# A change to a kernel

A Trainium2 kernel in raw Bass. Each change is traced through the code before it is run; then its result is given, and at the end why.

## The inputs

From the reference program:

~~~python
D_MODEL = 1024
BATCH = 1
SEQ = 256
DEPTH = 1
D_MIX = D_MODEL
ATTN_WIDTH = D_MIX // 2
HGRN_WIDTH = D_MIX - ATTN_WIDTH
ATTN_HEAD_DIM = 64
N_Q_HEADS = ATTN_WIDTH // ATTN_HEAD_DIM
N_KV_HEADS = 2
KV_WIDTH = N_KV_HEADS * ATTN_HEAD_DIM
WINDOW = 128
ATTN_BLOCK = 128
HGRN_HEAD_DIM = 128
N_HGRN_HEADS = HGRN_WIDTH // HGRN_HEAD_DIM
HGRN_CHUNK = 64
N_EXPERTS = 32
TOP_K = 4
D_EXPERT = D_MODEL
SWIGLU_LIMIT = 7.0
SWIGLU_ALPHA = 1.702
LN_EPS = 1e-5
RMS_EPS = 1e-6
DEEPNORM_ALPHA = (2.0 * DEPTH) ** 0.25
DEEPNORM_BETA = (8.0 * DEPTH) ** -0.25
IN_WIDTHS = (ATTN_WIDTH, KV_WIDTH, KV_WIDTH, HGRN_WIDTH, HGRN_WIDTH, HGRN_WIDTH, HGRN_WIDTH, HGRN_WIDTH)
IN_COLS = sum(IN_WIDTHS)
IN_SPLITS = tuple(int(c) for c in np.cumsum(IN_WIDTHS)[:-1])
kernel_name = 'hymba_swa_hgrn2_moe_encoder'
_drawn_inputs = setup_inputs
def setup_inputs(seed: int = 0) -> dict:
    key = jax.random.key(seed)
    ks = jax.random.split(key, 20)
    f32 = jnp.float32
    nrm = lambda k, shape, sc: jax.random.normal(k, shape, f32) * sc
    col_scale = jnp.concatenate([
        jnp.full((w,), sc, f32) for w, sc in zip(
            IN_WIDTHS, (1.0, 1.0, DEEPNORM_BETA, 1.0, DEEPNORM_BETA, 1.0, 1.0, 1.0))])
    return {
        'x': nrm(ks[0], (BATCH, SEQ, D_MODEL), 1.0),
        'emb_ln_g': 1.0 + nrm(ks[1], (D_MODEL,), 0.02),
        'emb_ln_b': nrm(ks[2], (D_MODEL,), 0.02),
        'w_in': nrm(ks[3], (DEPTH, D_MODEL, IN_COLS), D_MODEL ** -0.5) * col_scale,
        'attn_sink': nrm(ks[4], (DEPTH, N_Q_HEADS), 0.5),
        'hgrn_lb_logits': nrm(ks[5], (2, DEPTH + 1, HGRN_WIDTH), 0.1),
        'hgrn_norm_g': 1.0 + nrm(ks[6], (DEPTH, HGRN_WIDTH), 0.02),
        'w_out': nrm(ks[7], (DEPTH, D_MIX, D_MODEL), D_MIX ** -0.5 * DEEPNORM_BETA),
        'ln1_g': 1.0 + nrm(ks[8], (DEPTH, D_MODEL), 0.02),
        'ln1_b': nrm(ks[9], (DEPTH, D_MODEL), 0.02),
        'w_router': nrm(ks[10], (DEPTH, D_MODEL, N_EXPERTS), D_MODEL ** -0.5),
        'b_router': nrm(ks[11], (DEPTH, N_EXPERTS), 0.01),
        'w_up': nrm(ks[12], (DEPTH, N_EXPERTS, D_MODEL, 2 * D_EXPERT), D_MODEL ** -0.5),
        'b_up': nrm(ks[13], (DEPTH, N_EXPERTS, 2 * D_EXPERT), 0.01),
        'w_down': nrm(ks[14], (DEPTH, N_EXPERTS, D_EXPERT, D_MODEL), D_EXPERT ** -0.5 * DEEPNORM_BETA),
        'b_down': nrm(ks[15], (DEPTH, N_EXPERTS, D_MODEL), 0.01),
        'ln2_g': 1.0 + nrm(ks[16], (DEPTH, D_MODEL), 0.02),
        'ln2_b': nrm(ks[17], (DEPTH, D_MODEL), 0.02),
    }
def setup_inputs(seed=0):
    import zlib
    import numpy as np
    out = dict(_drawn_inputs(seed))
    spreads = {}
    factors = {'attn_sink': 4.59,
     'hgrn_norm_g': 4.64,
     'b_router': 2.935,
     'b_up': 8.0,
     'b_down': 8.0,
     'ln2_g': 2.864,
     'ln2_b': 2.874}
    for name, (base, spread) in spreads.items():
        noise = np.random.default_rng([zlib.crc32(name.encode()), seed]).standard_normal(out[name].shape)
        drawn = base * np.exp(spread * noise) if base else spread * noise
        out[name] = __import__('jax').numpy.asarray(drawn.astype(out[name].dtype))
    for name, factor in factors.items():
        out[name] = (out[name] * factor).astype(out[name].dtype)
    return out
~~~

## The kernel

This version passes the check below. Parts that the changes do not touch are left out, as marked.

~~~python
from contextlib import ExitStack
# ... lines 2 to 8 stand in the diff
ACT = mybir.ActivationFunctionType
AX_X = mybir.AxisListType.X
P = 128
TOPK = 4
WINDOW = 128
HG_CHUNK = 64
# ... lines 15 to 19 left out
SLOTS = 64
def counted(eng, sem):
    state = {"n": 0}
    def tick(ins):
        state["n"] += 1
        ins.then_inc(sem, 1)
    def settle():
        eng.wait_ge(sem, state["n"])
    def link(ins):
        tick(ins)
        settle()
    return link, tick, settle, state
def encoder_layer(nc, x, emb_ln_g, emb_ln_b, w_in, attn_sink, hgrn_lb_logits, hgrn_norm_g, w_out,
                  ln1_g, ln1_b, w_router, b_router, w_up, b_up, w_down, b_down, ln2_g, ln2_b, out):
    D = x.shape[2]
    KT = D // P
    TT = x.shape[1] // P
    TOK = TT * P
    NE = w_router.shape[2]
    FF = w_down.shape[2]
# ... lines 40 to 45 left out
    NPASS = NE + TOK * TOPK // (SLOTS + 1) + 1
    NPASS += NPASS % 2
    UPC, DNC = KT, KT // 2
    CHUNKS = UPC + DNC
    CW = 2 * FF
    A0, K0, Q0 = 0, HQ * DH, HQ * DH + 2 * NG * DH
    GROUPS = [("qa", A0, HQ * DH), ("kv", K0, 2 * NG * DH), ("zf0", Q0 + 2 * HW, HW), ("zf1", Q0 + 3 * HW, HW),
              ("qh", Q0, HW), ("ih", Q0 + HW, HW), ("zg", Q0 + 4 * HW, HW)]
# ... lines 54 to 72 stand in the diff
            return half[:, i, :]
        hg = [dict(k=wide(8 + d * 8), C=wide(9 + d * 8), A=wide(10 + d * 8), Dl=wide(11 + d * 8),
# ... lines 75 to 78 left out
        state = ring[:, 2, :].rearrange("p (d i n) -> p d i n", d=2, i=2)
        state3 = ring[:, 3, 0:1024].rearrange("p (d n) -> p d n", d=2)
# ... lines 81 to 90 stand in the diff
        route = hT[:, :, :].rearrange("p k n -> p (k n)")
        hot = route[:, 0:2 * TT * TOPK * NE].rearrange("p (m t j e) -> p m t j e", m=2, t=TT, j=TOPK)
        pick = route[:, 512:512 + TT * SLOTS].rearrange("p (t n) -> p t n", t=TT)
        gpick = route[:, 640:640 + TT * 2 * SLOTS].rearrange("p (t n) -> p t n", t=TT)
# ... lines 95 to 106 stand in the diff
        cat = catm[:, :].rearrange("p (t n) -> p t n", t=TT)
        mixa = sb("mixa", [P, 4 * NH * TOK])
# ... lines 109 to 113 left out
        SIDE = CHUNKS - len(side)
        va = sb("va", [P, TT, P])
        ident = sb("ident", [P, P])
# ... lines 117 to 130 left out
        embT = sb("embT", [P, 2, KT])
# ... lines 132 to 155 left out
        esel = sb("esel", [P, NPASS])
# ... lines 157 to 166 stand in the diff
                 "kpT_ready aT_ready S_ready chunk_used picked put_ps gath_done xg_ready xT_ps actT_ps "
                 "scat_done scat_read put_ready xT_ready actT_ready y_ready glu_ready sig_ready act_ready "
                 "acc_ready stored dve_step act_step pool_step tail_step").split()
        s = {n: sem(n) for n in names}
        win_in = [sem(f"win_in{i}") for i in range(WBUF)]
        proj_read = [sem(f"proj_read{i}") for i in range(len(GROUPS))]
        job_read = [sem(f"job_read{i}") for i in range(4)]
        chunk_in = [sem(f"chunk_in{i}") for i in range(CHUNKS)]
# ... lines 175 to 193 left out
        def job_is_done(eng, j):
            eng.wait_ge(s["job_done"], J[j] + 1)
        def job_is_read(eng, j):
            eng.wait_ge(job_read[J[j] % 4], J[j] // 4 + 1)
        def job_bank(j):
            return bank[J[j] % 4]
        def read(ins, j):
            ins.then_inc(job_read[J[j] % 4], 1)
# ... lines 202 to 205 left out
        def a_of(d):
# ... lines 207 to 218 stand in the diff
            return proj_bank(name, c)[:, :].rearrange("p (h n) -> p h n", h=2)
        def chunk_of(d, i):
            return i if d == 0 else NC - 1 - i
# ... lines 222 to 228 stand in the diff
        def load_chunk(sp, e, c, aside=False):
            dst = side[c - SIDE] if aside else ring[:, c, :]
# ... lines 231 to 245 stand in the diff
                    for i, v in enumerate((emb_ln_g, emb_ln_b)):
                        sp.dma_start(lnp[:, i, :], v.partition_broadcast(P)).then_inc(s["emb_in"], 16)
# ... lines 248 to 255 stand in the diff
            sp.dma_start(lnp[:, 0, :], ln1_g[0].partition_broadcast(P)).then_inc(s["ln1_in"], 16)
            sp.dma_start(lnp[:, 1, :], ln1_b[0].partition_broadcast(P)).then_inc(s["ln1_in"], 16)
# ... lines 258 to 264 left out
            sp.wait_ge(s["job_done"], J["o", 1, 0] + 1)
# ... lines 266 to 269 left out
            load_chunk(sp, 0, 3)
# ... lines 271 to 279 stand in the diff
            sp.wait_ge(s["x1_ready"], 2 * TT)
            sp.dma_start(lnp[:, 0, :], ln2_g[0].partition_broadcast(P)).then_inc(s["ln2_in"], 16)
            sp.dma_start(lnp[:, 1, :], ln2_b[0].partition_broadcast(P)).then_inc(s["ln2_in"], 16)
            def replaces(p, c):
                sp.wait_ge(s["chunk_used"], p * CHUNKS + c + 1)
# ... lines 285 to 300 left out
            npass = sp.value_load(plan[0:1, NPASS:NPASS + 1], min_val=NE, max_val=NPASS - 1)
# ... lines 302 to 313 left out
        def _(pool):
            link, _, _, _ = counted(pool, s["pool_step"])
            const, _, _, _ = counted(pool, s["consts"])
# ... lines 317 to 342 left out
            const(g.iota(part[:, :], pattern=[[0, 1]], base=0, channel_multiplier=1,
# ... lines 344 to 356 stand in the diff
        def _(act):
            a = nc.scalar
            link, tick, settle, _ = counted(act, s["act_step"])
            act.dma_start(rows[0:16, :], hgrn_lb_logits.rearrange("d i (h p) -> (d i h) p", p=P)).then_inc(s["rows_in"], 16)
            act.dma_start(rows[16:24, :], emb_ln_g.rearrange("(k p) -> k p", p=P)).then_inc(s["rows_in"], 16)
            act.dma_start(rows[24:32, :], emb_ln_b.rearrange("(k p) -> k p", p=P)).then_inc(s["rows_in"], 16)
# ... lines 363 to 367 left out
            def turned(kind, t, i):
                job_is_done(act, (kind, t, i))
                read(a.copy(hT[:, 4 * i:4 * i + 4, t * P:(t + 1) * P],
                            job_bank((kind, t, i))[:, :].rearrange("p (k n) -> p k n", k=4)), (kind, t, i))
            act.wait_ge(s["consts"], EPS_CONSTS)
# ... lines 373 to 392 stand in the diff
            act.dma_start(wr[:, :, :], w_router[0].rearrange("(k p) n -> p k n", p=P)).then_inc(s["par_in"], 16)
            act.dma_start(br[:, :], b_router[0].partition_broadcast(P)).then_inc(s["par_in"], 16)
# ... lines 395 to 401 left out
            def log_gate(d):
                act.wait_ge(s["logf_ready"], d + 1)
                a.activation(hg[d]["C"], hg[d]["qe"], ACT.Ln).then_inc(s["logf_in"], 1)
            def exps(d):
                act.wait_ge(s["exps_in"], 2 * d + 1)
                a.activation(hg[d]["qrel"], hg[d]["A"], ACT.Exp).then_inc(s["k_ready"], 1)
                a.activation(hg[d]["krel"], hg[d]["A"], ACT.Exp, scale=-1.0).then_inc(s["k_ready"], 1)
                act.wait_ge(s["exps_in"], 2 * d + 2)
# ... lines 410 to 425 left out
            def k_turned(d):
                job_is_done(act, ("kpT", d, TT - 1))
                for t in range(TT):
                    read(a.copy(kpt(d)[:, t, :], job_bank(("kpT", d, t))[:, :]), ("kpT", d, t))
# ... lines 430 to 447 stand in the diff
            log_gate(1)
            exps(0)
# ... lines 450 to 460 stand in the diff
            sig_out(1)
# ... lines 462 to 491 left out
            def tokens_in(p):
                act.wait_ge(s["gath_done"], p + 1)
                a.copy(xg, bank[0][:, :]).then_inc(s["xg_ready"], 1)
# ... lines 495 to 497 left out
            def expert_pass(p, last=False):
# ... lines 499 to 505 left out
                a.copy(putT[:, :], bank[2][:, 0:TOK]).then_inc(s["put_ready"], 1)
                act.wait_ge(s["actT_ps"], p + 1)
                a.copy(actT, bank[3][:, :]).then_inc(s["actT_ready"], 1)
# ... lines 509 to 522 stand in the diff
                expert_pass(p)
            expert_pass(last_pass, last=True)
# ... lines 525 to 527 left out
        def _(dve):
            v = nc.vector
            link, tick, settle, vstate = counted(dve, s["dve_step"])
# ... lines 531 to 539 left out
            for t in range(TT):
# ... lines 541 to 544 left out
                v.tensor_scalar(X[:, t, :], X[:, t, :], mv[:, t, 0:1], rstd[:, t:t + 1], ALU.subtract,
                                ALU.mult).then_inc(s["h_ready"], 1)
            dve.wait_ge(s["lb_ps"], 1)
            v.tensor_copy(embT[:, :, :], bank[7][:, 16:32].rearrange("p (m k) -> p m k", m=2)).then_inc(s["hT_params"], 1)
            tick(v.tensor_copy(lbt[:, :, :, :], bank[7][:, 0:16].rearrange("p (d i h) -> p d i h", d=2, i=2)))
            dve.wait_ge(s["hT_params"], 1)
# ... lines 551 to 576 stand in the diff
            link(v.tensor_tensor(lbs[:, :, :], lbe[:, :, 0, :], lbe[:, :, 1, :], ALU.add))
# ... lines 578 to 581 left out
            dve.wait_ge(s["emb_in"], 32)
# ... lines 583 to 591 left out
            dve.sem_inc(proj_read[GI["kv"]], 1)
            def cseq(ap):
                return ap.rearrange("p (c n) -> p c n", n=HG_CHUNK)
            def gates(d):
# ... lines 596 to 601 left out
                v.tensor_scalar(B["k"], B["qe"], -1.0, 1.0, ALU.mult, ALU.add).then_inc(s["logf_ready"], 1)
            def rescaled(d):
                B = hg[d]
                dve.wait_ge(s["logf_in"], d + 1)
                way = slice(None, None, -1) if d else slice(None)
                link(v.tensor_tensor_scan(B["C"][:, way], scanm, B["C"][:, way], 0.0, ALU.mult, ALU.add))
                last, ref = (HG_CHUNK - 1, HG_CHUNK // 2) if d == 0 else (0, HG_CHUNK - 1 - HG_CHUNK // 2)
                C3 = cseq(B["C"])
                shape = [P, NH * NC, HG_CHUNK]
                v.tensor_tensor(cseq(B["A"]), C3, C3[:, :, ref:ref + 1].broadcast_to(shape),
                                ALU.subtract).then_inc(s["exps_in"], 1)
# ... lines 613 to 619 stand in the diff
                settle()
                dve.sem_inc(proj_read[GI["qh"]], 1)
            def scaled(d):
                B = hg[d]
                dve.wait_ge(s["k_ready"], 4 * d + 4)
                last = HG_CHUNK - 1 if d == 0 else 0
                tick(v.tensor_copy(decay[:, d, :], cseq(B["qe"])[:, :, last]))
                v.tensor_tensor(B["kp"], B["kp"], B["k"], ALU.mult).then_inc(s["kpT_ready"], 1)
                v.tensor_tensor(B["qrel"], B["qrel"], qhT, ALU.mult).then_inc(s["aT_ready"], 1)
                v.tensor_tensor(B["krel"], B["krel"], B["k"], ALU.mult).then_inc(s["aT_ready"], 1)
                tick(v.memset(a_of(d), 0.0))
                settle()
                v.tensor_tensor(B["qe"], B["qe"], qhT, ALU.mult).then_inc(s["S_ready"], 1)
# ... lines 633 to 656 left out
            def mixed(b):
# ... lines 658 to 668 left out
                dve.sem_inc(job_read[J["pv", b, 0] % 4], 1)
# ... lines 670 to 676 left out
            def states(d, i):
# ... lines 678 to 681 left out
                else:
                    job_is_read(dve, ("kv", d, i - 1))
                    for h in range(NH):
                        w = slice(h * P, (h + 1) * P)
                        ins = v.scalar_tensor_tensor(out=S(d, i)[:, w], in0=S(d, i - 1)[:, w],
                                                     scalar=decay[:, d, h * NC + c:h * NC + c + 1], in1=ps[:, w],
                                                     op0=ALU.mult, op1=ALU.add)
                        if h < NH - 1:
# ... lines 690 to 704 stand in the diff
            q_in()
# ... lines 706 to 712 left out
            mixed(2)
            masked(0)
            masked(1)
            mixed(3)
            states(0, 0)
            states(1, 0)
            for t in range(TT):
                dve.wait_ge(s["zg_sig"], t + 1)
                link(v.tensor_tensor(gz[:, t, :], gz[:, t, :], proj_bank("zg", t)[:, :], ALU.mult))
                link(v.tensor_tensor(gz[:, t, :], gz[:, t, :], normg[:, :], ALU.mult))
            dve.sem_inc(proj_read[GI["zg"]], 1)
# ... lines 724 to 726 left out
            for t in range(TT):
# ... lines 728 to 735 left out
                dve.sem_inc(s["rec_cat"], 1)
                dve.sem_inc(job_read[J["o", t, 0] % 4], 1)
# ... lines 738 to 747 left out
            for t in range(TT):
# ... lines 749 to 757 left out
                for n in range(2):
# ... lines 759 to 765 left out
                    v.scalar_tensor_tensor(out=X[:, t, w], in0=X[:, t, w], scalar=rstd[:, t:t + 1],
                                           in1=lnp[:, 1, w], op0=ALU.mult, op1=ALU.add).then_inc(s["x1_ready"], 1)
# ... lines 768 to 770 left out
            dve.sem_inc(s["top_ready"], 1)
# ... lines 772 to 776 left out
            v.tensor_reduce(mask[:, :, :], hot[:, 0, :, :, :].rearrange("p t j e -> p t e j"), AX_X,
                            ALU.add).then_inc(s["mask_ready"], 1)
            dve.wait_ge(s["mask_ready"], 1)
            dve.wait_ge(s["rank_done"], 1)
            link(v.scalar_tensor_tensor(out=key[:, :, :], in0=bank[6][:, 0:TT * NE].rearrange("p (t e) -> p t e", t=TT),
                                        scalar=NOT_HERE, in1=mask[:, :, :], op0=ALU.add, op1=ALU.mult))
            v.tensor_scalar(key[:, :, :], key[:, :, :], -NOT_HERE, None, ALU.add).then_inc(s["key_ready"], 1)
# ... lines 784 to 790 stand in the diff
            for t in range(TT):
# ... lines 792 to 794 left out
            v.tensor_reduce(gate[:, :, :], hot[:, 1, :, :, :].rearrange("p t j e -> p t e j"), AX_X,
                            ALU.add).then_inc(s["gate_ready"], 1)
            link(v.tensor_copy(cnt[:, 0:1], bank[7][0:NE, 0:1]))
            for i in range(1, TOK // SLOTS):
                tick(v.tensor_scalar(cnt[:, i:i + 1], cnt[:, 0:1], float(SLOTS * i + 1), None, ALU.is_ge))
            settle()
# ... lines 801 to 807 stand in the diff
            link(v.scalar_tensor_tensor(out=dlt[:, 2, :], in0=dlt[:, 0, :], scalar=cnt[:, 4:5], in1=dlt[:, 1, :],
# ... lines 809 to 816 stand in the diff
                tick(v.tensor_scalar(acc[:, t, :], X[:, t, :], DEEP_ALPHA, None, ALU.mult))
            dve.wait_ge(s["plan_ps"], 1)
            v.tensor_copy(plan[0:1, 0:NPASS], bank[4][0:1, 0:NPASS]).then_inc(s["plan_ready"], 1)
            v.tensor_scalar(plan[0:1, NPASS:NPASS + 1], bank[4][0:1, NPASS:NPASS + 1], float(NE), None,
                            ALU.add).then_inc(s["plan_ready"], 1)
            v.tensor_scalar(plan[0:1, NPASS + 1:NPASS + 2], bank[4][0:1, NPASS:NPASS + 1], float(NE - 1), None,
                            ALU.add).then_inc(s["plan_ready"], 1)
# ... lines 824 to 826 left out
            dve.sem_inc(s["scat_read"], 1)
            done = vstate["n"]
            def scattered(p, q):
                dve.wait_ge(s["scat_done"], 4 * p + q + 1)
                w = slice((q % 2) * 512, (q % 2) * 512 + 512)
                v.tensor_tensor(acc[:, q // 2, w], acc[:, q // 2, w], bank[4 + q][:, :], ALU.add).then_inc(s["scat_read"], 1)
            def expert_pass(p, here, following, last=False):
                dve.wait_ge(s["put_ps"], p + 1)
                for t in range(TT):
                    v.tensor_scalar(gpick[:, t, :], iota_s[:, :, :].rearrange("p a n -> p (a n)"),
                                    keyp[:, t, here], gatep[:, t, here],
                                    ALU.is_equal, ALU.mult).then_inc(s["picked"], 1)
                dve.wait_ge(s["gath_done"], p + 1)
                dve.wait_ge(s["chunk_used"], p * CHUNKS + 2)
                for t in range(0 if last else TT):
                    v.tensor_scalar(pick[:, t, :], iota_s[:, 0, :], keyp[:, t, following], None,
                                    ALU.is_equal).then_inc(s["picked"], 1)
                if not last:
                    v.tensor_copy(bsel[:, :], esel[:, following].broadcast_to([P, SLOTS])).then_inc(s["picked"], 1)
                for n in range(2):
                    dve.wait_ge(s["chunk_used"], p * CHUNKS + UPC)
# ... lines 848 to 851 left out
                for n in range(2):
# ... lines 853 to 855 left out
                    v.scalar_tensor_tensor(out=lin[:, w], in0=lin[:, w], scalar=1.0, in1=glu[:, w],
                                           op0=ALU.add, op1=ALU.mult).then_inc(s["dve_step"], 1)
                    dve.wait_ge(s["dve_step"], done + 4 * p + 3 + n)
# ... lines 859 to 866 stand in the diff
                    scattered(p, q)
            dve.wait_ge(s["plan_ready"], 3)
            npass = dve.value_load(plan[0:1, NPASS:NPASS + 1], min_val=NE, max_val=NPASS - 1)
# ... lines 870 to 874 left out
            _, t3, s3, _ = counted(dve, s["tail_step"])
            dve.wait_ge(s["ln2_in"], 32)
            for t in range(TT):
                for n in range(2):
                    dve.wait_ge(s["scat_done"], 4 * npass + 2 * t + n + 1)
# ... lines 880 to 882 left out
            for t in range(TT):
# ... lines 884 to 891 left out
                for n in range(2):
                    w = slice(n * 512, n * 512 + 512)
                    v.scalar_tensor_tensor(out=acc[:, t, w], in0=acc[:, t, w], scalar=rstd[:, t:t + 1],
                                           in1=lnp[:, 1, w], op0=ALU.mult, op1=ALU.add).then_inc(s["acc_ready"], 1)
        @block.tensor
        def _(pe):
            mm = nc.tensor.matmul
            tr = nc.tensor.transpose
            pe.wait_ge(s["consts"], IDENT_CONSTS)
# ... lines 901 to 908 left out
            def project(name, half):
                u, g = UI[name, half], GI[name]
                if half == 0 and g == 1:
# ... lines 912 to 931 stand in the diff
                if name in ("zf0", "zf1", "qh", "qa"):
                    ins = products([(proj_bank(name, c)[:, side_by], tiles[c], slice(0, TOK)) for c in range(2)])
# ... lines 934 to 937 left out
                else:
                    ins = products([(proj_bank(name, t)[:, side_by], slice(0, 256), tiles[t]) for t in range(TT)],
                                   columns=False)
                ins.then_inc(s["proj_done"], 1)
            def mix_out(t, part_, n):
                if part_ == 0 and n == 0:
                    pe.wait_ge(proj_read[GI["zg" if t == 0 else "ih"]], 1)
                    pe.wait_ge(s["wout_in"], 32)
# ... lines 946 to 997 left out
            for step in STEPS:
# ... lines 999 to 1048 left out
                elif kind == "pT":
                    pe.wait_ge(s["prob_ready"], d + 1)
                    for q in range(2):
                        for kt in range(TT):
                            src = score[d % 2][:, (2 * i + q) * TOK + kt * P:(2 * i + q) * TOK + (kt + 1) * P]
# ... lines 1054 to 1099 left out
            def passes():
# ... lines 1101 to 1108 left out
                mm(bank[4][0:1, NPASS:NPASS + 1], cnt[:, 4:5], ones[0:NE, 0:1], start=True, stop=True).then_inc(s["plan_ps"], 1)
# ... lines 1110 to 1115 left out
            def gather_turned(p):
                pe.wait_ge(s["xg_ready"], p + 1)
                for i in range(4):
                    ins = tr(bank[1][:, i * P:(i + 1) * P], xg[:, i * P:(i + 1) * P], ident[:, :])
# ... lines 1120 to 1126 stand in the diff
                if c >= SIDE and isinstance(p, int) and p in (0, 2):
                    pe.wait_ge(side_in[c - SIDE], 16 if p == 0 else 32)
                    return side[c - SIDE]
                pe.wait_ge(chunk_in[c], 16 * p + 16 if c < SIDE or not isinstance(p, int) else 16)
                return ring[:, c, :]
            def hidden(p, last):
                pe.wait_ge(s["xT_ready"], p + 1)
                for k in range(KT):
                    wk = weights(p, k)
# ... lines 1136 to 1138 left out
                                     wk[:, c * FF + n * 512:c * FF + (n + 1) * 512], start=(k == 0), stop=(k == KT - 1))
                    ins.then_inc(s["chunk_used"], 1)
# ... lines 1141 to 1151 stand in the diff
                        pe.wait_ge(s["scat_read"], 4 * p + 1)
# ... lines 1153 to 1166 stand in the diff
                for t in range(TT):
                    ins = tr(bank[2][:, t * P:(t + 1) * P], gpick[:, t, :], ident[:, :])
                ins.then_inc(s["put_ps"], 1)
                if last:
# ... lines 1171 to 1177 stand in the diff
                    gather()
                else:
                    keep_warm(bank[0], 4)
                pe.wait_ge(s["actT_ready"], p + 1)
# ... lines 1182 to 1192 stand in the diff
            for t in range(TT):
# ... lines 1194 to 1196 left out
            pe.wait_ge(s["picked"], TT + 1)
            gather()
            pe.sem_inc(s["put_ps"], 1)
# ... lines 1200 to 1204 left out
            for c in range(SIDE, CHUNKS):
                pe.sem_inc(chunk_in[c], 32)
            npass = pe.value_load(plan[0:1, NPASS:NPASS + 1], min_val=NE, max_val=NPASS - 1)
            last_pass = pe.value_load(plan[0:1, NPASS + 1:NPASS + 2], min_val=NE - 1, max_val=NPASS - 2)
# ... lines 1209 to 1215 stand in the diff
        'w_router', 'b_router', 'w_up', 'b_up', 'w_down', 'b_down', 'ln2_g', 'ln2_b']
# ... lines 1217 to 1235 left out
~~~

## The check

Each version is built for the chip and then run in the instruction-level simulator with its race detector on. The run must end, and the outputs must be finite and agree with the reference within bounds. A version can fail by a data race, a semaphore race, a deadlock, NaN or inf, wrong values, a read of memory that it has not written, or a refusal by the build. The simulator fills memory that was never written with NaN and refuses most reads of bytes that still belong to an earlier tile.

## Change 1, to the kernel above

~~~diff
--- before.py
+++ after.py
@@ -2,7 +2,7 @@
 import concourse.bass as bass
 from concourse import mybir
 F32 = mybir.dt.float32
-F32R = mybir.dt.float32r
+BF16 = mybir.dt.bfloat16
 I32 = mybir.dt.int32
 U32 = mybir.dt.uint32
 ALU = mybir.AluOpType
@@ -54,19 +54,15 @@
     GI = {g[0]: n for n, g in enumerate(GROUPS)}
     UNITS = [(n, h) for n, _, w in GROUPS for h in range(w // 256)]
     UI = {u: i for i, u in enumerate(UNITS)}
-    WBUF = 3
+    WBUF = 6
     with ExitStack() as ctx:
         def sb(name, shape, dt=F32):
             return ctx.enter_context(nc.sbuf_tensor(name, shape, dt))
         def sem(name):
             return ctx.enter_context(nc.semaphore(name))
         bank = [ctx.enter_context(nc.psum_tensor(f"bank{i}", [P, 512], F32)) for i in range(8)]
-        with nc.sbuf_tensor("ring_r", [P, CHUNKS, CW], F32R) as ring_r, \
-                nc.sbuf_tensor("wbuf_r", [P, WBUF, 4096], F32R) as wbuf_r, \
-                nc.sbuf_tensor("hT_r", [P, KT, TOK], F32R) as hT_r:
-            pass
         ring = sb("ring", [P, CHUNKS, CW])
-        wbuf = sb("wbuf", [P, WBUF, 4096])
+        wbuf = sb("wbuf", [P, WBUF // 2, 4096])
         hT = sb("hT", [P, KT, TOK])
         half = ring[:, :, :].rearrange("p c (a n) -> p (c a) n", a=2)
         def wide(i):
@@ -81,10 +77,14 @@
         scanm = wide(7)
         def S(d, i):
             return state[:, d, i, :] if i < 2 else state3[:, d, :]
-        bup = wbuf[:, 0, 0:2 * FF]
-        ysb = wbuf[:, 0, 2048:3072]
-        xT = wbuf[:, 0, 3072:3584].rearrange("p (k s) -> p k s", k=KT)
-        actT = wbuf[:, 0, 3584:4096]
+        ysb = wbuf[:, 0, 0:512]
+        xT = wbuf[:, 0, 512:1024].rearrange("p (k s) -> p k s", k=KT)
+        actT = wbuf[:, 0, 1024:1536]
+        bup = wbuf[:, 0, 2048:3072]
+        bup16 = bup.bitcast(BF16)
+        braw = ring[0:3 * NE, 2, :]
+        bsplit = ring[:, 3, 0:1024]
+        bsplit16 = bsplit.bitcast(BF16)
         acc = wbuf[:, 2, 0:TT * D].rearrange("p (t n) -> p t n", t=TT)
         glu, lin, sig, act_ = (wbuf[:, 2, TT * D + i * 512:TT * D + (i + 1) * 512] for i in range(4))
         X = sb("X", [P, TT, D])
@@ -95,12 +95,8 @@
         keyp, gatep = (route[:, o:o + TT * NPASS].rearrange("p (t n) -> p t n", t=TT) for o in (1024, 1152))
         keyT = route[0:NE, 1280:1280 + TOK]
         dlt = route[0:NE, 1536:1536 + 3 * NPASS].rearrange("p (i n) -> p i n", i=3)
-        h_high = ring_r[:, 2, :].rearrange("p (k n) -> p k n", k=KT)
-        h_low = hT_r
-        def w_part(u, which):
-            return wbuf_r[:, u % WBUF, which * 2048:(which + 1) * 2048]
         def w_raw(u):
-            return wbuf[:, u % WBUF, 0:2048]
+            return wbuf[:, u % WBUF // 2, u % 2 * 2048:(u % 2 + 1) * 2048]
         lnp = sb("lnp", [P, 2, D])
         kpad = lnp[:, 0, :].rearrange("p (g o n) -> p g o n", g=NG, o=2)
         catm = sb("cat", [P, TT * D])
@@ -157,10 +153,11 @@
         base = sb("base", [NE, NPASS])
         plan = sb("plan", [1, NPASS + 2], I32)
         xg = dist[:, :, :].rearrange("p t n -> p (t n)")
-        bsel = sb("bsel", [P, SLOTS])
+        bsel = sb("bsel", [P, SLOTS], BF16)
+        trio = sb("trio", [P, NE])
         putT = sb("putT", [P, TOK])
-        names = ("x_in0 x_in1 emb_in rows_in high_act high_dve low_ready h_split ln1_in ln2_in par_in "
-                 "wout_in bias_in zeroed consts h_ready lb_ps proj_done job_done logf_ready logf_in exps_in "
+        names = ("x_in0 x_in1 emb_in rows_in ln1_in ln2_in par_in "
+                 "wout_in bias_in braw_in bup_split bup_in zeroed consts h_ready lb_ps proj_done job_done logf_ready logf_in exps_in "
                  "k_ready var_ready std_ready zg_sig mx_ready prob_ready attn_cat rec_cat rms_std mix_half "
                  "mix_done hT_params x1_ready logit_done top_ready g4_ready mask_ready gate_ready "
                  "rank_done ex_ready route_done key_ready sel_ready plan_ps plan_ready lbm_ready lb_exp "
@@ -207,12 +204,6 @@
             return hg[d]["A"][:, 0:TT * NH * HG_CHUNK].rearrange("p (t h n) -> p t h n", t=TT, h=NH)
         def unit_is_done(eng, name, half=1):
             eng.wait_ge(s["proj_done"], UI[name, half if (name, 1) in UI else 0] + 1)
-        BY_DVE = (9, 10)
-        def high_is_ready(eng, u):
-            if u in BY_DVE:
-                eng.wait_ge(s["high_dve"], BY_DVE.index(u) + 1)
-            else:
-                eng.wait_ge(s["high_act"], u + 1 - sum(b < u for b in BY_DVE))
         def tiles_of(ap, c):
             return ap.rearrange("p (h c n) -> p c h n", h=2, c=2)[:, c]
         def pair(name, c):
@@ -222,7 +213,7 @@
         w_in_v = w_in[0].rearrange("(k p) n -> p k n", p=P)
         w_out_v = w_out[0].rearrange("(k p) n -> p k n", p=P)
         up_v = w_up[0].rearrange("e (k p) n -> e k p n", p=P)
-        dn_v = w_down[0].rearrange("e (a i p) n -> e i p a n", a=2, p=P)
+        dn_v = w_down[0].rearrange("e (i p a) n -> e i p (a n)", p=P, a=2)
         x_v = x[0].rearrange("(t p) n -> p t n", p=P)
         out_v = out[0].rearrange("(t p) n -> p t n", p=P)
         block = ctx.enter_context(nc.Block())
@@ -231,15 +222,16 @@
             if c < UPC:
                 src = up_v[e, c] if isinstance(e, int) else up_v[bass.ds(e, 1), c].rearrange("a p n -> (a p) n")
             else:
-                dst = dst.rearrange("p (a n) -> p a n", a=2)
-                src = dn_v[e, c - UPC] if isinstance(e, int) else \
-                    dn_v[bass.ds(e, 1), c - UPC].rearrange("o p a n -> (o p) a n")
+                src = dn_v[e, c - UPC] if isinstance(e, int) else dn_v[bass.ds(e, 1), c - UPC].rearrange("o p n -> (o p) n")
             sp.dma_start(dst, src).then_inc(side_in[c - SIDE] if aside else chunk_in[c], 16)
         @block.sync
         def _(sp):
             for t in range(TT):
                 sp.dma_start(X[:, t, :], x_v[:, t, :]).then_inc(s[f"x_in{t}"], 16)
             for u, (name, h) in enumerate(UNITS):
+                if u == WBUF:
+                    for i in range(3):
+                        sp.dma_start(braw[i * NE:(i + 1) * NE, :], b_up[0]).then_inc(s["braw_in"], 16)
                 if u >= WBUF:
                     sp.wait_ge(s["proj_done"], u - WBUF + 1)
                 if u == 2:
@@ -248,8 +240,11 @@
                 c0 = GROUPS[GI[name]][1] + 256 * h
                 sp.dma_start(w_raw(u).rearrange("p (k n) -> p k n", k=KT),
                              w_in_v[:, :, c0:c0 + 256]).then_inc(win_in[u % WBUF], 16)
+            sp.wait_ge(s["proj_done"], 8)
+            sp.wait_ge(s["bup_split"], 7)
+            sp.dma_start(bup, bsplit).then_inc(s["bup_in"], 16)
             for i in range(2):
-                sp.wait_ge(s["proj_done"], len(UNITS) - 2 + i)
+                sp.wait_ge(s["proj_done"], len(UNITS) - 3 + 2 * i)
                 sp.dma_start(wbuf[:, 1 + i, :].rearrange("p (k n) -> p k n", k=4),
                              w_out_v[:, 4 * i:4 * i + 4, :]).then_inc(s["wout_in"], 16)
             sp.wait_ge(s["attn_cat"], len(BATCH))
@@ -271,9 +266,9 @@
             load_chunk(sp, 0, SIDE + 3, aside=True)
             sp.wait_ge(s["job_done"], J["catT", 3, 0] + 1)
             load_chunk(sp, 0, SIDE + 4, aside=True)
-            sp.wait_ge(s["zeroed"], 2)
-            sp.dma_start(bup[0:NE, :], b_up[0]).then_inc(s["bias_in"], 16)
-            sp.dma_start(ysb[0:NE, :], b_down[0]).then_inc(s["bias_in"], 16)
+            sp.wait_ge(s["zeroed"], 1)
+            for c in range(2):
+                sp.dma_start(ysb[c * SLOTS:c * SLOTS + NE, :], b_down[0][:, c * 512:(c + 1) * 512]).then_inc(s["bias_in"], 16)
             for c in range(SIDE, CHUNKS):
                 if c not in EARLY:
                     load_chunk(sp, 1, c)
@@ -344,13 +339,18 @@
                    allow_small_or_imprecise_dtypes=True))
             const(g.memset(esel[:, :], 0.0))
             const(g.memset(putT[:, :], 0.0))
-            low, _, _, _ = counted(pool, s["low_ready"])
-            for u in range(len(UNITS)):
-                high_is_ready(pool, u)
-                low(g.tensor_tensor(w_part(u, 0), w_raw(u), w_part(u, 1).bitcast(F32), ALU.subtract))
+            split, _, _, _ = counted(pool, s["bup_split"])
+            second, third = slice(NE, 2 * NE), slice(2 * NE, 3 * NE)
+            split(g.memset(bsplit[3 * NE:P, :], 0.0))
+            pool.wait_ge(s["braw_in"], 48)
+            split(g.tensor_copy(bsplit16[0:3 * NE, :], braw))
+            split(g.tensor_tensor(braw, braw, bsplit16[0:3 * NE, :], ALU.subtract))
+            split(g.tensor_copy(bsplit16[second, :], braw[second, :]))
+            split(g.tensor_copy(bsplit16[third, :], braw[third, :]))
+            split(g.tensor_tensor(braw[third, :], braw[third, :], bsplit16[third, :], ALU.subtract))
+            split(g.tensor_copy(bsplit16[third, :], braw[third, :]))
             zero, _, _, _ = counted(pool, s["zeroed"])
             pool.wait_ge(s["proj_done"], len(UNITS))
-            zero(g.memset(bup, 0.0))
             zero(g.memset(ysb, 0.0))
         CONSTS, EPS_CONSTS, IDENT_CONSTS = 12, 2, 3
         @block.scalar
@@ -373,20 +373,17 @@
             preload(ACT.Sqrt)
             for t in range(TT):
                 ln_std(0, t)
-            def high(u):
-                act.wait_ge(win_in[u % WBUF], 16 * (u // WBUF + 1))
-                a.copy(w_part(u, 1), w_raw(u)).then_inc(s["high_act"], 1)
-            high(0)
             act.wait_ge(s["hT_params"], 1)
             for t in range(TT):
                 job_is_done(act, ("hT", t, 0))
                 for k in range(4):
                     ins = a.activation(hT[:, k, t * P:(t + 1) * P], job_bank(("hT", t, 0))[:, k * P:(k + 1) * P],
                                        ACT.Identity, bias=embT[:, 1, k:k + 1], scale=embT[:, 0, k:k + 1])
-                    tick(ins)
-                settle()
-                read(a.copy(h_high[:, 0:4, t * P:(t + 1) * P], hT[:, 0:4, t * P:(t + 1) * P]), ("hT", t, 0))
-            high(1)
+                    if k < 3:
+                        tick(ins)
+                    if k == 2:
+                        settle()
+                read(ins, ("hT", t, 0))
             preload(ACT.Exp)
             act.dma_start(sink[:, :], attn_sink[0].partition_broadcast(P)).then_inc(s["par_in"], 16)
             act.dma_start(normg[:, :], hgrn_norm_g[0].partition_broadcast(P)).then_inc(s["par_in"], 16)
@@ -430,18 +427,13 @@
             def sig_out(t):
                 unit_is_done(act, "zg")
                 a.activation(gz[:, t, :], proj_bank("zg", t)[:, :], ACT.Sigmoid).then_inc(s["zg_sig"], 1)
-            high(2)
             unit_is_done(act, "qa")
             q4 = qaT.rearrange("p j n -> p (j n)")
             tick(a.copy(tiles_of(q4, 0), pair("qa", 0)))
             a.copy(tiles_of(q4, 1), pair("qa", 1)).then_inc(proj_read[GI["qa"]], 1)
-            for u in (3, 4, 5, 6):
-                high(u)
             sig_gate(0)
-            high(7)
             log_gate(0)
             probs(0)
-            high(8)
             sig_gate(1)
             probs_turned(0)
             probs(1)
@@ -450,11 +442,9 @@
             probs(2)
             probs_turned(1)
             exps(1)
-            high(11)
             probs(3)
             probs_turned(2)
             k_turned(0)
-            high(12)
             k_turned(1)
             probs_turned(3)
             sig_out(0)
@@ -509,14 +499,13 @@
                 if not last:
                     tokens_in(p + 1)
                 act.wait_ge(s["chunk_used"], (p + 1) * CHUNKS)
-                for n in range(1 if last else 2):
-                    a.copy(ysb[:, n * 512:(n + 1) * 512], bank[2 + n][:, :]).then_inc(s["y_ready"], 1)
+                a.copy(ysb, bank[2][:, :]).then_inc(s["y_ready"], 1)
             tokens_in(0)
             preload(ACT.Sigmoid)
             act.wait_ge(s["plan_ready"], 3)
             act.wait_ge(s["bias_in"], 32)
             act.sem_inc(s["put_ready"], 1)
-            act.sem_inc(s["y_ready"], 2)
+            act.sem_inc(s["y_ready"], 1)
             last_pass = act.value_load(plan[0:1, NPASS + 1:NPASS + 2], min_val=NE - 1, max_val=NPASS - 2)
             expert_pass(0)
             with act.Fori(1, last_pass) as p:
@@ -551,26 +540,19 @@
             for t in range(TT):
                 job_is_done(dve, ("hT", t, 1))
                 for k in range(4):
-                    tick(v.tensor_scalar(hT[:, 4 + k, t * P:(t + 1) * P], job_bank(("hT", t, 1))[:, k * P:(k + 1) * P],
-                                         embT[:, 0, 4 + k:5 + k], embT[:, 1, 4 + k:5 + k], ALU.mult, ALU.add))
-                for k in range(4):
-                    ins = v.tensor_scalar(h_high[:, 4 + k, t * P:(t + 1) * P], job_bank(("hT", t, 1))[:, k * P:(k + 1) * P],
+                    ins = v.tensor_scalar(hT[:, 4 + k, t * P:(t + 1) * P], job_bank(("hT", t, 1))[:, k * P:(k + 1) * P],
                                           embT[:, 0, 4 + k:5 + k], embT[:, 1, 4 + k:5 + k], ALU.mult, ALU.add)
                     if k < 3:
                         tick(ins)
-                settle()
+                    if k == 2:
+                        settle()
                 read(ins, ("hT", t, 1))
-            for t in range(TT):
-                tt = slice(t * P, (t + 1) * P)
-                for i in range(2):
-                    k4 = slice(4 * i, 4 * i + 4)
-                    job_is_read(dve, ("hT", t, i))
-                    v.tensor_tensor(h_low[:, k4, tt], hT[:, k4, tt], h_high[:, k4, tt].bitcast(F32),
-                                    ALU.subtract).then_inc(s["h_split"], 1)
             link(v.tensor_tensor(lbs[:, :, :], lbt[:, :, 0, :], lbt[:, :, 1, :], ALU.max))
             v.tensor_tensor(lbe[:, :, :, :], lbt[:, :, :, :],
                             lbs[:, :, :].unsqueeze(2).broadcast_to([P, 2, 2, NH]), ALU.subtract).then_inc(s["lbm_ready"], 1)
             dve.wait_ge(s["consts"], CONSTS)
+            link(v.tensor_tensor(trio[:, :], ident[:, 0:NE], ident[:, NE:2 * NE], ALU.add))
+            link(v.tensor_tensor(trio[:, :], trio[:, :], ident[:, 2 * NE:3 * NE], ALU.add))
             link(v.scalar_tensor_tensor(out=dist[:, :, :], in0=dist[:, :, :], scalar=-1.0, in1=dist[:, :, :],
                                         op0=ALU.mult, op1=ALU.min))
             dve.wait_ge(s["lb_exp"], 1)
@@ -613,7 +595,6 @@
                 v.tensor_tensor(cseq(B["Dl"]), C3[:, :, last:last + 1].broadcast_to(shape), C3,
                                 ALU.subtract).then_inc(s["exps_in"], 1)
             def q_in():
-                high(10)
                 unit_is_done(dve, "qh")
                 tick(v.tensor_copy(tiles_of(qhT, 0), pair("qh", 0)))
                 tick(v.tensor_copy(tiles_of(qhT, 1), pair("qh", 1)))
@@ -690,15 +671,11 @@
                             tick(ins)
                 read(ins, ("kv", d, i))
             dve.wait_ge(s["par_in"], 64)
-            def high(u):
-                dve.wait_ge(win_in[u % WBUF], 16 * (u // WBUF + 1))
-                v.tensor_copy(w_part(u, 1), w_raw(u)).then_inc(s["high_dve"], 1)
             gates(0)
             scores(0)
             rescaled(0)
             scores(1)
             gates(1)
-            high(9)
             mixed(0)
             scores(2)
             rescaled(1)
@@ -784,7 +761,7 @@
             dve.wait_ge(s["key_ready"], 1)
             for t in range(TT):
                 v.tensor_scalar(pick[:, t, :], iota_s[:, 0, :], key[:, t, 0:1], None, ALU.is_equal).then_inc(s["picked"], 1)
-            v.tensor_copy(bsel[:, :], ident[:, 0:1].broadcast_to([P, SLOTS])).then_inc(s["picked"], 1)
+            v.tensor_copy(bsel[:, :], trio[:, 0:1].broadcast_to([P, SLOTS])).then_inc(s["picked"], 1)
             dve.wait_ge(s["g4_ready"], TT)
             link(v.reciprocal(gs[:, :], gs[:, :]))
             link(v.tensor_tensor(g4[:, :, :], g4[:, :, :], gs[:, :].unsqueeze(2).broadcast_to([P, TT, TOPK]), ALU.mult))
@@ -801,7 +778,8 @@
             v.tensor_reduce(cnt[:, 4:5], cnt[:, 1:4], AX_X, ALU.add).then_inc(s["ex_ready"], 1)
             dve.wait_ge(s["route_done"], 1)
             tick(v.tensor_copy(keyT, bank[5][0:NE, 0:TOK]))
-            tick(v.tensor_copy(putT[0:NE, :], bank[5][0:NE, TOK:2 * TOK]))
+            for c in range(2):
+                tick(v.tensor_copy(putT[c * SLOTS:c * SLOTS + NE, :], bank[5][0:NE, TOK:2 * TOK]))
             link(v.tensor_scalar(cnt[:, 5:6], bank[7][0:NE, 1:2], float(NE), None, ALU.add))
             link(v.tensor_scalar(dlt[:, 0, :], iota_s[0:NE, 0, 0:NPASS], cnt[:, 5:6], None, ALU.subtract))
             link(v.tensor_scalar(dlt[:, 1, :], dlt[:, 0, :], 0.0, None, ALU.is_ge))
@@ -809,8 +787,9 @@
                                         op0=ALU.is_lt, op1=ALU.mult))
             link(v.tensor_scalar(dlt[:, 0, :], dlt[:, 0, :], 1.0, -float(SLOTS), ALU.add, ALU.mult))
             tick(v.tensor_tensor(base[:, :], dlt[:, 0, :], dlt[:, 2, :], ALU.mult))
-            tick(v.tensor_copy(esel[0:NE, NE:NPASS], dlt[:, 2, NE:NPASS]))
-            tick(v.tensor_copy(esel[0:NE, 0:NE], ident[0:NE, 0:NE]))
+            for i in range(3):
+                tick(v.tensor_copy(esel[i * NE:(i + 1) * NE, NE:NPASS], dlt[:, 2, NE:NPASS]))
+            tick(v.tensor_copy(esel[:, 0:NE], trio[:, :]))
             settle()
             dve.sem_inc(s["sel_ready"], 1)
             for t in range(TT):
@@ -859,8 +838,6 @@
                     dve.wait_ge(s["sig_ready"], 2 * p + n + 1)
                     v.tensor_tensor(act_[:, w], lin[:, w], sig[:, w], ALU.mult).then_inc(s["act_ready"], 1)
                 if last:
-                    dve.wait_ge(s["chunk_used"], (p + 1) * CHUNKS)
-                    v.tensor_copy(ysb[:, 512:1024], bank[3][:, :]).then_inc(s["y_ready"], 1)
                     return
                 dve.wait_ge(s["scat_read"], 4 * p + 1)
                 for q in range(4):
@@ -912,20 +889,13 @@
                     pe.wait_ge(s["lbm_ready"], 1)
                 if half == 0 and g >= 2:
                     pe.wait_ge(proj_read[g - 2], 1)
-                w_low, w_high = (w_part(u, i).rearrange("p (k n) -> p k n", k=KT) for i in range(2))
+                w = w_raw(u).rearrange("p (k n) -> p k n", k=KT)
+                pe.wait_ge(win_in[u % WBUF], 16 * (u // WBUF + 1))
                 def products(outs, columns=True):
-                    for i, (wp, hp) in enumerate(((w_high, h_high), (w_high, h_low), (w_low, h_high))):
-                        if i == 0:
-                            high_is_ready(pe, u)
-                        elif i == 1 and u == 0:
-                            pe.wait_ge(s["h_split"], 2 * TT)
-                        elif i == 2:
-                            pe.wait_ge(s["low_ready"], u + 1)
-                        for k in range(KT):
-                            for out, wc, hc in outs:
-                                ops = (wp[:, k, wc], hp[:, k, hc])
-                                ins = mm(out, *(ops if columns else ops[::-1]), start=(i == 0 and k == 0),
-                                         stop=(i == 2 and k == KT - 1))
+                    for k in range(KT):
+                        for out, wc, hc in outs:
+                            ops = (w[:, k, wc], hT[:, k, hc])
+                            ins = mm(out, *(ops if columns else ops[::-1]), start=(k == 0), stop=(k == KT - 1))
                     return ins
                 tiles = [slice(i * P, (i + 1) * P) for i in range(2)]
                 side_by = slice(half * 256, half * 256 + 256)
@@ -1120,7 +1090,8 @@
                 ins.then_inc(s["xT_ps"], 1)
             def scatter(start=True, stop=True):
                 for q in range(4):
-                    mm(bank[4 + q][:, :], putT[:, (q // 2) * P:(q // 2 + 1) * P], ysb[:, (q % 2) * 512:(q % 2 + 1) * 512],
+                    r = slice((q % 2) * SLOTS, (q % 2 + 1) * SLOTS)
+                    mm(bank[4 + q][:, :], putT[r, (q // 2) * P:(q // 2 + 1) * P], ysb[r, :],
                        start=start, stop=stop).then_inc(s["scat_done"], 1)
             NPICK = 2 * TT + 1
             def weights(p, c):
@@ -1141,11 +1112,11 @@
                     if k == 0:
                         if isinstance(p, int) and p == 0:
                             places()
-                            pe.wait_ge(s["bias_in"], 32)
+                            pe.wait_ge(s["bup_in"], 16)
                         for n in range(2):
                             for c in range(2):
                                 mm(bank[n][c * SLOTS:(c + 1) * SLOTS, :], bsel[:, :],
-                                   bup[:, c * FF + n * 512:c * FF + (n + 1) * 512], start=False, stop=False)
+                                   bup16[:, c * FF + n * 512:c * FF + (n + 1) * 512], start=False, stop=False)
                     if isinstance(p, int) and (p, k) == (0, 4):
                         passes()
                     if last and k == 3:
@@ -1153,14 +1124,14 @@
                         for q in range(4):
                             mm(bank[4 + q][:, :], ident[:, :], acc[:, q // 2, (q % 2) * 512:(q % 2 + 1) * 512],
                                start=True, stop=False)
-                        pe.wait_ge(s["y_ready"], 2 * p + 2)
+                        pe.wait_ge(s["y_ready"], p + 1)
                         pe.wait_ge(s["put_ready"], p + 1)
                         scatter(start=False, stop=False)
             def expert_pass(p, last=False):
                 hidden(p, last)
                 if not last:
                     pe.wait_ge(s["scat_read"], 4 * p + 1)
-                    pe.wait_ge(s["y_ready"], 2 * p + 2)
+                    pe.wait_ge(s["y_ready"], p + 1)
                     pe.wait_ge(s["put_ready"], p + 1)
                     scatter()
                 pe.wait_ge(s["picked"], NPICK * p + TT + 1 + TT)
@@ -1171,7 +1142,7 @@
                     keep_warm(bank[3], 12)
                 pe.wait_ge(s["act_ready"], 2 * p + 2)
                 for i in range(4):
-                    ins = tr(bank[3][:, i * P:(i + 1) * P], act_[:, i * P:(i + 1) * P], ident[:, :])
+                    ins = tr(bank[3][:, i * P:(i + 1) * P], act_[:, (i // 2) * 256 + i % 2:(i // 2 + 1) * 256:2], ident[:, :])
                 ins.then_inc(s["actT_ps"], 1)
                 if not last:
                     pe.wait_ge(s["picked"], NPICK * p + 2 * TT + 2 + TT)
@@ -1182,11 +1153,12 @@
                 pe.wait_ge(s["put_ready"], p + 2)
                 for i in range(DNC):
                     wk = weights(p, UPC + i)
-                    for n in range(2):
+                    for a in range(2):
+                        at = (i % 2 * 2 + a) * P + i // 2 * SLOTS
                         for c in range(2):
-                            ins = mm(bank[2 + n][c * SLOTS:(c + 1) * SLOTS, :], actT[:, i * P + c * SLOTS:i * P + (c + 1) * SLOTS],
-                                     wk[:, c * D + n * 512:c * D + (n + 1) * 512],
-                                     start=(i == 0), stop=(i == DNC - 1))
+                            ins = mm(bank[2][c * SLOTS:(c + 1) * SLOTS, :], actT[:, at:at + SLOTS],
+                                     wk[:, a * D + c * 512:a * D + (c + 1) * 512],
+                                     start=(i == 0 and a == 0), stop=(i == DNC - 1 and a == 1))
                     ins.then_inc(s["chunk_used"], 1)
                     if i == 1 and not last:
                         gather_turned(p + 1)
@@ -1209,7 +1181,7 @@
             with pe.Fori(3, last_pass) as p:
                 expert_pass(p)
             expert_pass(last_pass, last=True)
-            pe.wait_ge(s["y_ready"], 2 * npass + 2)
+            pe.wait_ge(s["y_ready"], npass + 1)
             pe.wait_ge(s["put_ready"], npass + 1)
             scatter(start=False)
 _INS = ['x', 'emb_ln_g', 'emb_ln_b', 'w_in', 'attn_sink', 'hgrn_lb_logits', 'hgrn_norm_g', 'w_out', 'ln1_g', 'ln1_b',
~~~

### Trace

**Step 1. The hunks, in order.**
- Dtypes: `F32R` goes, `BF16` comes.
- Buffers: `WBUF` 3 to 6 over a `wbuf` of [P, 3, 4096]. The `ring_r`, `wbuf_r` and `hT_r` aliases go.
- Views: `ysb`, `xT`, `actT`, `bup` move inside `wbuf[:, 0]`. New are `braw` (ring chunk 2) and `bsplit` (ring chunk 3, first 1024 columns).
- `w_raw` is re-indexed. `bsel` turns bf16. `trio` and the semaphores `braw_in`, `bup_split`, `bup_in` are new; `high_*`, `low_ready`, `h_split` go.
- `dn_v` changes its row order, and `load_chunk` follows.
- SP: three `braw` loads, a `bup` copy, new `wout` thresholds, `b_down` in two halves.
- Pool: seven `split` operations replace the low parts; one memset goes.
- ACT and DVE: the `high` calls go, hT is written once, `ysb` is copied once, `trio`/`esel`/`putT` fills change.
- PE: one product pass instead of three, K=64 scatter, bf16 bias matmul, strided transposes, down output in bank 2 alone.

**Step 2. Weight slots.** The units are qa 0,1; kv 2; zf0 3,4; zf1 5,6; qh 7,8; ih 9,10; zg 11,12, so 13. `u % WBUF // 2` parses as `(u % 6) // 2`. Unit 0 is at buffer 0 low half, unit 1 at its high half, unit 6 back at slot 0, unit 12 also slot 0. Load 6 waits `proj_done >= 1`, load 12 waits 7, so each slot's last reader is done. PE waits `win_in[0]` at 16, 32, 48 for units 0, 6, 12. These agree.

**Step 3. Later tenants of `wbuf`.** `bup` lies in slot 1, last read by unit 7; the copy waits `proj_done >= 8`. `wout` into buffer 1 waits 10 (units 8 and 9 done), into buffer 2 waits 12 (units 10 and 11 done). `ysb` lies in slot 0, whose last unit is 12; the pool memset waits 13. All covered.

**Step 4. hT without the split.** Is the last of four writes a sound signal? ACT ticks k=0,1,2, settles at k=2, then issues k=3, and `read(ins, ("hT", t, 0))` rides on k=3. DVE has the same form. The signal implies all four. The old PE code reached `h_high` on `high_act` alone at i=0, and ACT raised that before writing it, so the PE wait for the hT reads must sit in lines left out. It keyed on the same `job_read`.

**Step 5. Bias split arithmetic.** Row blocks 0:32, 32:64, 64:96 each hold b. After the first copy all hold hi; the residue is b−hi; block 1 becomes mid; block 2 becomes mid, then its residue's bf16. Rows 96:128 are zeroed. Every `split` settles, so GpSimd core order is not in doubt. `trio` has a 1 where p mod 32 = e for p < 96, so `bsel` sums hi+mid+low. The bf16 view of 1024 fp32 columns has 2048 columns, and `c*FF + n*512` ends at 2048. The operands fit.

**Step 6. Down projection.** Chunk i, partition p, half a holds row 256i+2p+a. Transposed block b has hidden index c*512 + (b//2)*256 + 2p + b%2 at columns b*128+c*64. For chunk i that needs c = i//2 and b = (i%2)*2+a, which is `at`. For i=0, a=0: 0. For i=3, a=1: 3*128+64 = 448. Correct. The start flags for c=0 and c=1 fall on partitions 0–63 and 64–127. The Trainium skill's PSUM page makes the clearing per bank and quadrant, so neither group clears the other.

**Step 7. Scatter.** `putT` carries the same slots in rows 0–63 and 64–127, and `ysb` carries output half c in rows c*64. q picks rows by q%2, each q with its own bank, so the two row tiles never share a bank. `y_ready` starts at 1 and gains one per pass; the waits are `p + 1` and `npass + 1`. The `ysb` overwrite waits `(p + 1) * CHUNKS`, which follows the scatter in PE order. Closed.

**Step 8. Ring chunk 2: who else lives there?** `state = ring[:, 2, :]` and `braw = ring[0:3 * NE, 2, :]` are the same bytes on partitions 0–95. Pool reads and rewrites `braw` in its seven splits. DVE writes `S(0, 0)` and `S(1, 0)` in `states(0, 0)` and `states(1, 0)`. What orders the Pool accesses before those writes? Apart from the settles of Pool's own `split` calls, the waits on the new semaphores are Pool's `braw_in` 48, SP's `bup_split` 7, and PE's `bup_in` 16. DVE has none.

**Step 9. Is there an order through another engine?** SP passes `bup_split` only after issuing all 13 unit loads (the last needs `proj_done` 7), so no `win_in` carries it. After it, SP issues `bup` and `wout`. PE meets `wout_in` in `mix_out`, and for t=0 first waits `proj_read[GI["zg"]]`. DVE raises that by `dve.sem_inc(proj_read[GI["zg"]], 1)`, after `states(0, 0)` and `states(1, 0)` in its own program. That path arrives after the writes. The t=1 path waits for `ih`; its place in `STEPS` is left out. Pool's next signal, `zeroed`, is waited for by SP, later still. `consts` is raised before the splits. The old tenant, `h_high`, was read by PE and so was ordered by PE's own program before the kv job; Pool gives no such order.

**Step 10. Chunk 3.** `bsplit` covers `state3`, that is `S(d, 2)`. The SP copy `sp.dma_start(bup, bsplit)` reads it, and only PE waits `bup_in`, at k=0 of pass 0. DVE's `states(d, 2)` has no wait of its own on `bup_in`. The DMA page says completion is not FIFO per issuing engine. `load_chunk(sp, 0, 3)` also overwrites those bytes after waiting for an output job, not for `bup_in`. `scanm = wide(7)` is the other half of the chunk and is untouched.

**Step 11. Forecast.** The arithmetic, slots, counts and operand shapes hold, and nothing printed blocks. The splits probably finish long before the state writes, so the values should come out right. Still, Pool's accesses to ring chunk 2 and DVE's state writes have no printed chain of waits between them, and neither have the `bup` copy's read and the later writes to chunk 3. A race detector that follows semaphores should report the first pair. The doubt is the unseen `STEPS` order and lines around `states`, where no new semaphore appears. A data race is the forecast.

Verdict before the run: it fails with a data race (chance of passing: 27 in 100).

### Result

The version failed with a data race.

~~~text
RaceCondition: Single-core race (core 0)
WRITE(ring) without proper synchronization with prior op READ(ring) which is Pool instruction #28, but this WRITE is only synchronized with Pool instructions through #24.
Prior Instruction I-370 :  PL TensorCopy wait:S[bup_split]>=3 out=[dt.bfloat16@ring_set+1585152:[[49152, 32], [1, 2048]]] in=[dt.float32@ring_set+790528:[[24576, 32], [1, 2048]]]  update:S[bup_split]++1
Current Instruction I-863 : DVE TensorCopy wait:S[job_done]>=33 out=[dt.float32@ring_set+4096:[[24576, 128], [1, 512]]] in=[dt.float32@bank0_set:[[512, 128], [1, 512]]]  update:S[job_read0]++1
~~~

## Trying a fix

Step 8 found this fault. I-370, Pool #28, is the fourth split, reading `braw[second, :]` in chunk 2; I-863 is DVE's `S(0, 0)` write there, ordered with Pool only through #24. Waiting on `bup_in` before the state writes covers the splits and step 10's chunk 3 read.

~~~diff
--- before.py
+++ after.py
@@ -692,4 +692,5 @@
             masked(1)
             mixed(3)
+            dve.wait_ge(s["bup_in"], 16)
             states(0, 0)
             states(1, 0)
~~~

SP issues the `bup` copy only after `bup_split` reaches 7, so its completion orders all seven splits and the read of `bsplit` before every later state write. No cycle should arise: `q_in()` has already needed `proj_done` 9, SP needs 8, and Pool waits only for the `braw` loads. One DMA makes 16 the full count. The remaining risk is a second fault further on, in the down projection, scatter or tail, that this race hid. Chance of passing: 85 in 100.

The patched version passed the check.

The pass confirms that the added wait orders the bias split and the copy's read before the state writes. It was not run on a chip. The patch cures the fault. It orders more than the reported pair needs: `states(0, 0)` and `states(1, 0)` need only `bup_split` at 7, and the wait on `bup_in` could stand before the first `states(d, 2)`, whose call is not printed. That split placement was not run. That Pool waits only for the `braw` loads is partly a guess, since some of its lines are left out.

## Why change 1 failed

The deciding rule is in the message: an engine's write must be synchronized with every earlier read of its bytes by another engine, here DVE's write with Pool's read.

In the kernel before change 1, `h_high` held this chunk and PE read it, so PE's own order before the kv job most likely protected the state; the `STEPS` order is left out.

A chip could be harmed: the Trainium skill's architecture page says that engines synchronize only through semaphores and calls unsynced access a real hazard. A late Pool would read state as bias, or subtract into the state. How often that would happen was not measured.

The trace in hindsight. The forecast was right, by the real cause. Steps 8 and 9 decided it.

One count is loose, in step 8, if it is read as said of each split: "Pool reads and rewrites `braw` in its seven splits". The memset touches only `bsplit`; six splits read `braw` and two, the subtractions, write it.

Step 9 left the `STEPS` order open and step 11 the lines around `states`; the message settles both for the chunk 2 pair. Step 4 also rested on left-out PE waits.

Step 10's second pair, `states(d, 2)` against the copy's read of `bsplit`, is not named by the message. In the patched version the added wait precedes every state write, as far as the calls are printed. For `load_chunk(sp, 0, 3)` the order likely follows through the output job, whose lines are partly left out.

To carry over. When a change gives scratch bytes to another engine, list the next writer of those bytes (and, where the new engine writes them, the next reader) and find a wait, its own or one in a chain that leads to it, that covers the new engine's last access and any DMA that reads them; a semaphore that only other engines wait on does not protect that next access unless a chain of waits leads from them to it.
